# A change to a kernel

A Trainium2 kernel in raw Bass. Each change is traced through the code before it is run; then its result is given, and at the end why.

## The inputs

From the reference program:

~~~python
D_MODEL = 1024
BATCH = 1
SEQ = 1024
DEPTH = 1
DEC_BATCH = 8
DEC_SEQ = 4
PAST_LEN = 4096
PAGE_SIZE = 128
N_Q_HEADS = 8
N_KV_HEADS = 2
Q_PER_KV = N_Q_HEADS // N_KV_HEADS
HEAD_DIM = 64
ATTN_WIDTH = N_Q_HEADS * HEAD_DIM
KV_WIDTH = N_KV_HEADS * HEAD_DIM
CMP_BLOCK = 32
CMP_STRIDE = 16
CMP_RATIO = CMP_BLOCK // CMP_STRIDE
SLC_BLOCK = 64
N_SELECT = 16
WINDOW = 512
WIN_Q_BLOCK = 128
SLC_Q_BLOCK = 64
SSM_WIDTH = D_MODEL // 2
SSM_GROUP = 16
N_SSM_GROUPS = SSM_WIDTH // SSM_GROUP
SSM_STATE = 64
DT_MIN = 1e-3
DT_MAX = 1e-1
N_BUCKETS = 32
MAX_DISTANCE = 128
D_FF = 4 * D_MODEL
IN_SPLITS = (ATTN_WIDTH,) + (KV_WIDTH,) * 6 + (3 * N_Q_HEADS, SSM_WIDTH, D_MODEL, D_MODEL)
IN_WIDTH = sum(IN_SPLITS)
RMS_EPS = 1e-6
NEG_INF = -1e30
TINY = 1e-30
kernel_name = 'nsa_s5_parallel_hybrid_step'
~~~

The reference program's inputs, by name, type and shape:

~~~text
x_prompt: float32 [1, 1024, 1024]
x_sample: float32 [8, 4, 1024]
cache_k_cmp: float32 [1, 320, 128, 2, 64]
cache_v_cmp: float32 [1, 320, 128, 2, 64]
cache_k_slc: float32 [1, 320, 128, 2, 64]
cache_v_slc: float32 [1, 320, 128, 2, 64]
cache_k_win: float32 [1, 8, 512, 2, 64]
cache_v_win: float32 [1, 8, 512, 2, 64]
state_ssm_re: float32 [1, 8, 32, 64]
state_ssm_im: float32 [1, 8, 32, 64]
page_table: int32 [8, 32]
c_prompt: float32 [1, 1024]
c_sample: float32 [8, 1024]
rel_bias: float32 [32, 8]
w_ada: float32 [1, 1024, 6144]
b_ada: float32 [1, 6144]
g_norm_mix: float32 [1, 1024]
g_norm_mlp: float32 [1, 1024]
w_in: float32 [1, 1024, 3864]
cmp_pe: float32 [1, 2, 32, 64]
cmp_w1: float32 [1, 2, 32, 64, 64]
cmp_b1: float32 [1, 2, 64]
cmp_w2: float32 [1, 2, 64, 64]
ssm_lambda_re: float32 [1, 32, 64]
ssm_lambda_im: float32 [1, 32, 64]
ssm_log_dt: float32 [1, 32]
ssm_b_re: float32 [1, 32, 64, 16]
ssm_b_im: float32 [1, 32, 64, 16]
ssm_c_re: float32 [1, 32, 16, 64]
ssm_c_im: float32 [1, 32, 16, 64]
ssm_d: float32 [1, 512]
w_glu: float32 [1, 512, 512]
w_br_attn: float32 [1, 512, 1024]
w_br_ssm: float32 [1, 512, 1024]
w_out: float32 [1, 1024, 1024]
w_ff1: float32 [1, 1024, 4096]
w_ff2: float32 [1, 4096, 1024]
g_final: float32 [1024]
~~~

## The kernel

This version passes the check below. Parts that the changes do not touch are left out, as marked.

~~~python
from contextlib import ExitStack
import numpy as np
import concourse.bass as bass
from concourse import mybir
ALU = mybir.AluOpType
ACT = mybir.ActivationFunctionType
F32 = mybir.dt.float32
F32R = mybir.dt.float32r
I32 = mybir.dt.int32
U32 = mybir.dt.uint32
AXX = mybir.AxisListType.X
P = 128
D = 1024
KD = D // P
T = 1024
TB = T // P
NSEQ, TS = 8, 4
NS = NSEQ * TS
NT = T + NS
SL = NT // 3
HQ, G, R, HD = 8, 2, 4, 64
KVW = G * HD
PAST, PAGE = 4096, 128
NPAGE = PAST // PAGE
NPHYS = 5 * NSEQ * NPAGE // 4
CHK = 16
WIN = 512
# ... lines 28 to 46 left out
def load_wait(eng, sem, n):
    eng.wait_ge(sem, 16 * n)
# ... lines 49 to 53 left out
    def sem(name):
        taken.append(nc.alloc_semaphore(name=f"{name}_{stage}"))
        return taken[-1]
# ... lines 57 to 67 left out
def stage_inputs(nc, e):
    NBLK = ADA_EARLY // 4
    with ExitStack() as c:
        sb = lambda n, s, d=F32: c.enter_context(nc.sbuf_tensor(n, s, d))
        sem = stage_semaphores(nc, c, "in")
# ... lines 73 to 114 left out
        def _(act):
# ... lines 116 to 143 left out
            for k in range(KD // 2):
                act.activation(e.hT[:, k, 0:T], e.hT[:, k, 0:T], ACT.Identity, bias=e.mod[:, k, 0:1], scale=amp[:, k, 0:1]).then_inc(modulated, 1)
# ... lines 146 to 203 left out
        def _(dve):
# ... lines 205 to 239 left out
            for k in range(KD // 2, KD):
                dve.tensor_scalar(e.hT[:, k, 0:T], e.hT[:, k, 0:T], amp[:, k, 0:1], e.mod[:, k, 0:1], ALU.mult, ALU.add).then_inc(modulated, 1)
# ... lines 242 to 249 left out
def stage_ssm(nc, e):
# ... lines 251 to 253 left out
    with ExitStack() as c:
        sb = lambda n, s, d=F32: c.enter_context(nc.sbuf_tensor(n, s, d))
        sem = stage_semaphores(nc, c, "ssm")
# ... lines 257 to 264 left out
        big = sb("big", [P, 4 * NT])
# ... lines 266 to 314 left out
        S = {n: sem(n) for n in names}
# ... lines 316 to 391 left out
        def _(pe):
# ... lines 393 to 409 left out
            for i in range(LC + 1):
                if i >= 2:
                    pe.wait_ge(S["u_kept"], i - 1)
                for k in range(KD):
                    if i < LC:
                        mm = pe.matmul(bank[6 + i % 2], e.hT[:, k, 0:T].rearrange("p (c k) -> p c k", k=LC)[:, :, i], wu[:, k, :],
                                       start=(k == 0), stop=(k == KD - 1))
                        continue
                    for t in range(TS):
                        mm = pe.matmul(bank[6 + i % 2][32 * t:32 * t + NSEQ, :], e.hT[:, k, T:NT].rearrange("p (n t) -> p n t", t=TS)[:, :, t],
# ... lines 420 to 444 left out
            def inputs(half):
                for ci in range(2):
                    for jj in range(H8):
                        j = half * H8 + jj
# ... lines 449 to 556 left out
        def _(act):
# ... lines 558 to 615 left out
            for b in range(LC):
                act.wait_ge(S["z_turned"], b + 1)
                act.activation(zT[:, :, 0:T].rearrange("p q (c k) -> p q c k", k=LC)[:, :, :, b],
                               bank[6 + b % 2][:, :].rearrange("p (q c) -> p q c", q=4), ACT.Copy).then_inc(S["z_kept"], 1)
            act.wait_ge(S["z_turned"], LC + 1)
            for k in range(TS):
                ins = act.activation(zT[:, :, T:NT].rearrange("p q (n t) -> p q n t", t=TS)[:, :, :, k],
# ... lines 623 to 629 left out
        def _(dve):
# ... lines 631 to 733 left out
            for half in range(2):
                j0 = half * H8
                jj = slice(j0, j0 + H8)
                dve.wait_ge(S["g_turned"], 4 * half + 4)
# ... lines 738 to 741 left out
                dve.wait_ge(S["inputs_done"], half + 1)
# ... lines 743 to 755 left out
                if half:
# ... lines 757 to 769 left out
                dve.wait_ge(S["states_scanned"], half + 1)
# ... lines 771 to 789 left out
def table_steps(nc, e, sb, sem):
# ... lines 791 to 798 left out
    bias_table_loaded, masked_row_set, onehot_loaded, bias_products, line_kept, lines_stored, bias_tiles_loaded, cleared, near_bias_kept, cmp_weights_loaded, cmp_rows_loaded, pe_turned, cmp_bias_kept, cmp_bias_products, pages_loaded, row_index_step, queries_laid = (sem(n) for n in (
        "bias_table_loaded", "masked_row_set", "onehot_loaded", "bias_products", "line_kept", "lines_stored", "bias_tiles_loaded", "cleared", "near_bias_kept", "cmp_weights_loaded", "cmp_rows_loaded", "pe_turned", "cmp_bias_kept", "cmp_bias_products",
        "pages_loaded", "row_index_step", "queries_laid"))
    rb = nc.dram_tensor("bias_lines", (P, HQ, BW), F32, kind="Internal").ap()
    bank = e.bank
    line_ap = lambda off, ap: bass.AP(tensor=rb.tensor, offset=off, ap=ap)
    def loads(sp):
        sp.dma_start(tab[0:NB, :], e.rel_bias).then_inc(bias_table_loaded, 16)
        sp.dma_start(oh[:, :], e.onehot_in).then_inc(onehot_loaded, 16)
        for kv in range(2):
            sp.dma_start(perow[:, kv, :], e.cmp_pe[0, kv].rearrange("(a s) d -> a (s d)", s=2)).then_inc(cmp_rows_loaded, 16)
            sp.dma_start(b1row[:, kv, :], e.cmp_b1[:, kv, :]).then_inc(cmp_rows_loaded, 16)
        for kv in range(2):
            for j in range(2):
                sp.dma_start(e.w1T[:, kv, :, j, :], e.cmp_w1[0, kv, 16 * j:16 * j + 16].rearrange("(a s) d e -> (s d) a e", s=2))\
                  .then_inc(cmp_weights_loaded, 16)
            sp.dma_start(e.w2[:, kv, :], e.cmp_w2[0, kv]).then_inc(cmp_weights_loaded, 16)
        for sub in range(8):
            sp.dma_start(ptab[sub:P:8, :], bass.AP(tensor=e.page_table.tensor, offset=0, ap=[[1, 16], [16, 2 * NSEQ]]),
                         allow_slow_non_contiguous=True).then_inc(pages_loaded, 16)
    def store_line(sp, q):
        sp.wait_ge(line_kept, 1)
        sp.dma_start(rb[32 * q:32 * q + 32].rearrange("p h w -> h p w"), line[:, None, :].to_broadcast([HQ, 32, BW])).then_inc(lines_stored, 16)
    def spread(sp, m):
# ... lines 823 to 835 left out
    def loaded(sp):
        load_wait(sp, bias_tiles_loaded, 2 + 4 * 7)
        load_wait(sp, cmp_weights_loaded, 6)
    def clear(pool):
        pool.memset(e.bnew[:, :, :], NEG).then_inc(cleared, 1)
        pool.memset(e.qbd[:, :, :], 0.0).then_inc(cleared, 1)
    def queries(pool):
        pool.wait_ge(cleared, 2)
        for g in range(G):
            for r in range(R):
                a = (g * R + r) * TS
                ins = pool.tensor_copy(e.qbd[g * HD:(g + 1) * HD, :, a:a + TS],
                                       e.qT[g * HD:(g + 1) * HD, r, T:NT].rearrange("p (n t) -> p n t", t=TS))
                ins.then_inc(queries_laid, 1)
                pool.wait_ge(queries_laid, g * R + r + 1)
    def lines(pe):
# ... lines 852 to 860 left out
        for kv in range(2):
            mm = pe.transpose(bank[7][:, 256 + kv * 16:256 + kv * 16 + 16], perow[:, kv, :], e.ident[0:16, 0:16])
        mm.then_inc(pe_turned, 1)
    def compressor_bias(pe):
# ... lines 865 to 868 left out
        for kv in range(2):
            o = bank[6][0:HD, kv:kv + 1]
            for x in range(16):
                pe.matmul(o, e.w1T[:, kv, x % 8, x // 8, :], peT[:, kv, x:x + 1], start=(x == 0), stop=False)
            mm = pe.matmul(o, b1row[:, kv, :], e.ones[0:1, 0:1], start=False, stop=True)
        mm.then_inc(cmp_bias_products, 1)
    def near_bias(act):
# ... lines 876 to 878 left out
    def mask_row(dve):
        dve.memset(tab[NB:NB + 1, :], NEG).then_inc(masked_row_set, 1)
    def keep_line(dve):
# ... lines 882 to 885 left out
    def keep_compressor_bias(dve):
        dve.wait_ge(cmp_bias_products, 1)
        for kv in range(2):
            dve.tensor_copy(e.cbias[:, kv:kv + 1], bank[6][0:HD, kv:kv + 1]).then_inc(cmp_bias_kept, 1)
    def rows(dve):
        load_wait(dve, pages_loaded, 8)
        dve.tensor_copy(pf[:, :], ptab[:, :]).then_inc(row_index_step, 1)
        dve.wait_ge(row_index_step, 1)
# ... lines 894 to 914 stand in the diff
        h_hi, h_split, w_hi, w_split, products, kept, turned, rows_kept, values_laid, ones_set = (sem(n) for n in (
            "h_hi", "h_split", "w_hi", "w_split", "products", "kept", "turned", "rows_kept", "values_laid", "ones_set"))
        w_loaded = [sem(f"w_loaded{i}") for i in range(2)]
        rows_stored = [sem(f"rows_stored{i}") for i in range(2)]
        block = c.enter_context(nc.Block())
        win = e.w_in[0].rearrange("(k p) n -> p k n", p=P)
# ... lines 921 to 926 left out
        def loads_of(x):
            return sum(2 if NK <= y < NK + R else 1 for y in range(x % 2, x + 1, 2))
        @block.sync
        def _(sp):
            prompt_out = (e.p_k_cmp, e.p_v_cmp, e.p_k_slc, e.p_v_slc, e.p_k_win, e.p_v_win)
            sample_out = (e.s_k_cmp, e.s_v_cmp, e.s_k_slc, e.s_v_slc, e.s_k_win, e.s_v_win)
            for x in range(NX):
                if x >= 2:
                    sp.wait_ge(products, 3 * (x - 1))
                if NK <= x < NK + R:
                    for g in range(G):
                        a = Q0 + (g * R + x - NK) * HD
                        sp.dma_start(arena[:, x % 2, :, g * HD:(g + 1) * HD], win[:, :, a:a + HD]).then_inc(w_loaded[x % 2], 16)
                else:
                    a = KV0 + ROWS_OF[x] * KVW if x < NK else GN0
# ... lines 942 to 946 left out
                if 4 <= x < 4 + NK:
# ... lines 948 to 950 left out
                    first = 0 if i < 4 else TB - WIN // P
                    sp.dma_start(prompt_out[i][0, 0].rearrange("(b p) g d -> p b (g d)", p=P), rows[:, j % 2, first:TB, :]).then_inc(rows_stored[j % 2], 16)
                    if i < 4:
                        sp.dma_start(sample_out[i][0].rearrange("n t g d -> (n t) (g d)"), rows[0:NS, j % 2, TB, :]).then_inc(rows_stored[j % 2], 16)
                    else:
                        sp.dma_start(sample_out[i][0, :, WIN - TS:WIN].rearrange("n t g d -> n t (g d)"),
                                     rows[0:NS, j % 2, TB, :]).then_inc(rows_stored[j % 2], 16)
                if x >= 7:
                    t_spread(sp, x - 7)
            for i in range(2):
                load_wait(sp, rows_stored[i], NK)
            t_loaded(sp)
        @block.gpsimd
        def _(pool):
            t_clear(pool)
            pool.memset(e.vslc[:, :, HD:2 * HD], 1.0).then_inc(ones_set, 1)
            pool.memset(e.vwin[:, :, HD:2 * HD], 1.0).then_inc(ones_set, 1)
            for b, (j, dst) in enumerate(((1, e.vslc), (3, e.vwin))):
                pool.wait_ge(rows_kept, 3 * (j + 1))
# ... lines 970 to 975 stand in the diff
        def _(pe):
            for x in range(NX):
                if x == 2:
                    t_lines(pe)
                if x == 8:
                    t_compressor_bias(pe)
                pe.wait_ge(w_split, x + 1)
                for s in range(3):
# ... lines 984 to 990 left out
                if 1 <= x <= NK:
                    j = x - 1
                    pe.wait_ge(kept, 3 * (j + 1))
                    held = turn_in[:, j // 2, :] if j % 2 and j < 4 else turn_in[:, j % 2, :] if j >= 4 else e.kT[:, j // 2, :]
                    for b, (t0, t1) in enumerate(batches):
# ... lines 996 to 1001 left out
                        mm.then_inc(turned, 1)
        @block.scalar
        def _(act):
# ... lines 1005 to 1012 left out
            for x in range(NX):
                for s in range(3):
# ... lines 1015 to 1017 left out
                    if x >= NK + R:
                        ins = act.activation(e.gates[:, third(s)], src[0:3 * HQ, 0:SL], ACT.Sigmoid)
                    elif x >= NK:
                        ins = act.activation(e.qT[:, x - NK, third(s)], src[:, 0:SL], ACT.Copy, scale=HD ** -0.5)
                    elif x in (0, 2):
                        ins = act.activation(e.kT[:, x // 2, third(s)], src[:, 0:SL], ACT.Copy)
                    else:
                        if x >= 4:
                            act.wait_ge(turned, 3 * (2 * (x - 4) + 2))
                        ins = act.activation(turn_in[:, x // 2 if x < 4 else x % 2, third(s)], src[:, 0:SL], ACT.Copy)
# ... lines 1028 to 1033 left out
        def _(dve):
# ... lines 1035 to 1044 left out
            for x in range(1, NX):
                if x == 2:
                    t_keep_line(dve)
                if x == 3:
                    t_rows(dve)
                if x == 8:
                    t_keep_compressor_bias(dve)
                if x < NX - 1:
                    weights_lo(x + 1)
                if x <= NK:
                    j = x - 1
                    if j >= 2:
                        load_wait(dve, rows_stored[j % 2], 2 * (j // 2))
                        if j in (3, 5):
                            dve.wait_ge(values_laid, 3 * (j // 2))
                    for b, (t0, t1) in enumerate(batches):
                        n = valid(t0)
                        dve.wait_ge(turned, 3 * j + b + 1)
# ... lines 1063 to 1075 stand in the diff
        xlo = sb("x_lo", [P, 8, 512], F32R)
        low = sb("low", [HD, 512])
        hid = sb("hid", [HD, G, 256])
        w1hi = sb("w1_hi", [P, 2, 8, 2, HD], F32R)
        w1lo = nc.alloc_sbuf_tensor_at("w1_lo", [P, 2, 8, 2, HD], F32R, offset=e.at_w1)
        pages_landed = [sem(f"pages_landed{i}") for i in range(2)]
        prompt_rows_landed = [sem(f"prompt_rows_landed{i}") for i in range(2)]
        (w1_hi_set, w1_split, regrouped, turned, hi_kept, lo_kept, pairs_done, low_kept, sums_done, hidden_done, outputs_done, outputs_kept,
         hidden_cleared) = (sem(n) for n in (
            "w1_hi_set", "w1_split", "regrouped", "turned", "hi_kept", "lo_kept", "pairs_done", "low_kept", "sums_done", "hidden_done", "outputs_done",
            "outputs_kept", "hidden_cleared"))
        block = c.enter_context(nc.Block())
        bank = e.bank
        rows = [x.rearrange("a b (c s) g d -> (a b c) (s g d)", s=CHK) for x in (e.cache_k_cmp, e.cache_v_cmp)]
        by_group = lambda t: t.rearrange("p (g c) -> p g c", g=G)
# ... lines 1091 to 1096 stand in the diff
        def regrouping(i, half):
            return (byg[:, i % 2, half, :, :, :].rearrange("p g s d -> p s g d"),
                    raw[:, i % 2, half, :].rearrange("p (s g d) -> p s g d", g=G, d=HD))
# ... lines 1100 to 1128 stand in the diff
                o = bank[6 + i % 2]
                if kv == 0:
                    for g in range(G):
                        mm = pe.matmul(o[g * HD:(g + 1) * HD, 0:C], e.w2[:, 0, :], hid[:, g, 0:C], start=True, stop=True)
                else:
                    for half in range(max(C // P, 1)):
                        m = min(C, P)
                        for g in range(G):
                            a = half * P + g * HD
                            mm = pe.matmul(o[0:m, a:a + HD], hid[:, g, half * P:half * P + m], e.w2[:, 1, :], start=True, stop=True)
                mm.then_inc(outputs_done, 1)
# ... lines 1140 to 1149 stand in the diff
                    for g in range(G):
                        s = 2 * (2 * sp2 + a)
# ... lines 1152 to 1158 stand in the diff
            for i in range(NI):
                C, kv = NCK[i], i % 2
                out = bank[4 + i % 2][:, 0:G * C]
                if i >= 2:
                    pe.wait_ge(sums_done, i - 1)
                for sp in range(8):
                    if sp % 2 == 0:
                        pe.wait_ge(lo_kept, first[i] + (sp // 2 + 1) * NH[i])
                    hi, lo = (w[:, kv, sp, :, :].rearrange("p j e -> p (j e)") for w in (w1hi, w1lo))
                    x = slice(0, G * C)
# ... lines 1169 to 1173 left out
                    if i + 1 < NI and NH[i + 1] == 1 and sp % 2 == 1:
                        turn(i + 1, sp // 2)
                    if i + 1 < NI and NH[i + 1] == 2 and sp % 2 == 1:
# ... lines 1177 to 1180 left out
            second(NI - 1)
        def move(i, b, dst):
            m, half, sp2 = min(NCK[i], P), b % NH[i], b // NH[i]
            src = bank[(first[i] + b) % 4][:, 0:4 * m].rearrange("p (a g c) -> p a g c", a=2, g=G)
            to = dst[:, 2 * sp2:2 * sp2 + 2, 0:G * NCK[i]].rearrange("p a (g c) -> p a g c", g=G)[:, :, :, half * P:half * P + m]
            return src, to
        @block.scalar
        def _(act):
            def keep_hi(i, b):
                act.wait_ge(turned, first[i] + b + 1)
                if i >= 1 and b % NH[i] == 0:
                    act.wait_ge(pairs_done, 4 * (i - 1) + b // NH[i] + 1)
                src, to = move(i, b, xhi)
                act.activation(to, src, ACT.Copy).then_inc(hi_kept, 1)
            def keep_low(i):
                C = NCK[i]
                act.wait_ge(pairs_done, 4 * (i + 1))
                if i >= 1:
                    act.wait_ge(sums_done, i)
                act.activation(low[:, 0:G * C], bank[4 + i % 2][HD:P, 0:G * C], ACT.Copy).then_inc(low_kept, 1)
            def hidden(i):
                C = NCK[i]
# ... lines 1203 to 1209 stand in the diff
                    keep_low(i - 2)
                n = 4 * NH[i] if i < NI else 0
                for b in range(n):
                    keep_hi(i, b)
                    if b == n // 2 - 1:
                        if i >= 2:
                            hidden(i - 2)
                if i == NI:
                    hidden(NI - 2)
            keep_low(NI - 1)
            hidden(NI - 1)
        @block.vector
        def _(dve):
            def keep_lo(i, b):
                dve.wait_ge(hi_kept, first[i] + b + 1)
                src, to = move(i, b, xlo)
                dve.tensor_tensor(to, src, move(i, b, xhi)[1], ALU.subtract).then_inc(lo_kept, 1)
            def sums(i):
                C = NCK[i]
                dve.wait_ge(low_kept, i + 1)
                if i >= 1:
                    dve.wait_ge(outputs_done, i)
# ... lines 1232 to 1243 stand in the diff
                    ins = dve.tensor_copy(e.kcT[:, n, :], o[:, 0:C])
                else:
                    ins = dve.tensor_copy(e.vc[:, n, :, :], o[:, 0:2 * P].rearrange("p (h f) -> p h f", h=2))
                ins.then_inc(outputs_kept, 1)
# ... lines 1248 to 1254 stand in the diff
                if i >= 3:
                    keep(i - 3)
                for b in range(n):
                    if b == 0 and i >= 2:
                        sums(i - 2)
                    keep_lo(i, b)
                if i == NI:
                    sums(NI - 2)
            keep(NI - 2)
            sums(NI - 1)
            keep(NI - 1)
# ... lines 1266 to 1277 left out
def stage_prompt(nc, e):
# ... lines 1279 to 1286 left out
    assert NADA == len(ada_at)
# ... lines 1288 to 1322 left out
    with ExitStack() as c:
        sb = lambda n, s, d=F32: c.enter_context(nc.sbuf_tensor(n, s, d))
        sem = stage_semaphores(nc, c, "prompt")
        gT = sb("gT", [P, TB, 3 * HQ])
        pr = sb("pr", [P, NPR, T])
# ... lines 1328 to 1334 left out
        klo = sb("k_lo", [P, 2, G, T], F32R)
        kst = sb("k_stack", [P, 2, G, T], F32R)
        q_hi, q_lo, q_crossed, k_hi, k_ready, k_cleared, k_crossed = (sem(n) for n in ("q_hi", "q_lo", "q_crossed", "k_hi", "k_ready", "k_cleared", "k_crossed"))
        (gates_turned, gates_kept, scores_done, dve_chain, maxima_done, exps_done, reciprocals_done, scaled, cmp_scaled, turned, turned_kept,
         values_done, outputs_kept) = (sem(n) for n in (
            "gates_turned", "gates_kept", "scores_done", "dve_chain", "maxima_done", "exps_done", "reciprocals_done", "scaled", "cmp_scaled", "turned",
# ... lines 1341 to 1356 left out
        def _(sp):
# ... lines 1358 to 1367 left out
            for j in range(NADA):
                if j % R == 2 and j // R + 1 < TB:
                    cross(j // R + 1)
                if j >= 2:
                    sp.wait_ge(turned, number["ada", j - 2] + 1)
                a = (ADA_EARLY + j) * P
                sp.dma_start(wada[:, j % 2], e.w_ada[0].rearrange("(k p) n -> p k n", p=P)[:, :, a:a + P]).then_inc(ada_loaded[j % 2], 16)
                if j == 2 * R:
                    sp.dma_start(gscr, e.gates[:, T:NT]).then_inc(gates_stored, 16)
                if 3 * R <= j < 3 * R + NSEQ:
                    load_wait(sp, gates_stored, 1)
                    n = j - 3 * R
                    for br in range(3):
                        sp.dma_start(e.gd[32 * (n % 4):32 * (n % 4) + 32, n // 4, br:br + 1],
                                     bass.AP(tensor=gscr.tensor, offset=br * HQ * NS + n * TS, ap=[[NS, HQ], [1, TS]]),
# ... lines 1383 to 1385 left out
        def _(pe):
# ... lines 1387 to 1422 left out
            def turn(u):
# ... lines 1424 to 1428 left out
                for y in range(-(-tiles[u] // 4)):
# ... lines 1430 to 1432 left out
                    mm.then_inc(turned, 1)
# ... lines 1434 to 1456 left out
            for s in range(NU + LAG + 4):
# ... lines 1458 to 1464 left out
                if v in ada_at:
                    x = ada_at[v]
                    load_wait(pe, ada_loaded[x % 2], x // 2 + 1)
                    ada_products(pe, free_bank(number["ada", x])[:, 0:P], wada[:, x % 2], e.scT).then_inc(turned, 1)
                if v - 2 in ada_at:
# ... lines 1470 to 1472 left out
                    ada_sums(pe, b[:, 0:NC9], partial[:, :], e).then_inc(turned, 1)
# ... lines 1474 to 1514 left out
        def _(act):
            def copies(u):
                n = U[u][5] // HQ if is_cmp(u) else P
                for y in range(-(-tiles[u] // 4)):
                    t0, t1 = 4 * y, min(4 * y + 4, tiles[u])
                    x = number["turn", u, y]
                    act.wait_ge(turned, x + 1)
# ... lines 1522 to 1532 left out
            act.activation(kst[0:HD, :, 0, :], e.kT[0:HD, :, 0:T], ACT.Copy).then_inc(k_hi, 1)
            for s in range(NU + LAG + 5):
# ... lines 1535 to 1537 left out
                if v in ada_at:
                    g = number["ada", ada_at[v]]
                    act.wait_ge(turned, g + 1)
                    act.activation(partial[:, :], turn_bank(g)[:, 0:P], ACT.Copy).then_inc(turned_kept, 1)
                if v - 2 in ada_at:
                    f = ADA_EARLY + ada_at[v - 2]
                    g = number["mod", ada_at[v - 2]]
                    act.wait_ge(turned, g + 1)
# ... lines 1546 to 1551 left out
                if s < NU:
                    act.wait_ge(maxima_done, s + 1)
                    if s >= NPR:
                        act.wait_ge(turned, turned_after[s - NPR])
# ... lines 1556 to 1562 left out
        def _(dve):
# ... lines 1564 to 1572 left out
            dve.tensor_copy(kst[HD:P, :, 1, :], e.kT[HD:P, :, 0:T]).then_inc(k_hi, 1)
            dve.wait_ge(k_hi, 2)
            for br in range(2):
                for g in range(G):
                    h = slice(g * HD, (g + 1) * HD)
                    dve.tensor_tensor(klo[h, br, g, :], e.kT[h, br, 0:T], kst[h, br, g, :], ALU.subtract).then_inc(k_ready, 1)
            def maxima(u):
                qb, r, br, g, lo, n = U[u]
                dve.wait_ge(scores_done, u + 1)
                if br == CMP:
                    w = n // HQ
                    c0 = max(0, 8 * qb - 9)
                    rows = cmp_score(u).rearrange("p g (r n) -> p g r n", r=R)
                    near = rows[:, :, :, c0:w]
                    link(dve.tensor_tensor(near, near, e.bc[:, :, c0 - (8 * qb - 9):16].rearrange("p (g r) c -> p g r c", g=G), ALU.add))
                    link(dve.tensor_reduce(cmax[:, :, :], rows, AXX, ALU.max))
                    dve.tensor_tensor(rows, rows, cmax[:, :, :].unsqueeze(3).to_broadcast([P, G, R, w]), ALU.subtract).then_inc(maxima_done, 1)
# ... lines 1590 to 1625 left out
def stage_decode(nc, e):
    NR = 8
    NBAT, M = 2, 4
    W = PAST + NS
    BLK = 64
    NBK = PAST // BLK
# ... lines 1632 to 1635 left out
    with ExitStack() as c:
        sb = lambda n, s, d=F32: c.enter_context(nc.sbuf_tensor(n, s, d))
        sem = stage_semaphores(nc, c, "decode")
        ring_own = sb("ring", [P, NR - 1, CHK, KVW])
        spare = e.bt[:, :, :].rearrange("p h x -> p (h x)").rearrange("p (s x) -> p s x", s=CHK)
# ... lines 1641 to 1675 left out
        rows = [x.rearrange("a b (c s) g d -> (a b c) (s g d)", s=CHK) for x in (e.cache_k_slc, e.cache_v_slc)]
# ... lines 1677 to 1694 left out
        def _(pool):
            for x in range(NBAT * 16):
                kv, b, half, m = x // 16, x // 8 % 2, x // 4 % 2, x % 4
                if 8 <= x < 24:
                    pool.wait_ge(keys_turned, KG * ((x - 8) // 8) + M * (4 * half + 4) + m + 1)
                elif x >= 24:
                    pool.wait_ge(values_read, 4 * half + m + 1)
                col = 2 * (M * b + m) + half
                pool.indirect_dma_start(ring[x % NR].rearrange("p s x -> p (s x)"), None, rows[kv],
                                        bass.IndirectOffsetOnAxis(ap=e.rowidx[:, col:col + 1], axis=0)).then_inc(ring_landed[x % NR], 16)
        @block.tensor
        def _(pe):
            def keys(b, y):
                for m in range(M):
# ... lines 1709 to 1711 left out
                    elif (y - 1) % 4 == 0:
# ... lines 1713 to 1732 left out
            def turn(b, y):
# ... lines 1734 to 1738 left out
                for t in range(4 * y, min(4 * y + 4, NTL)):
# ... lines 1740 to 1742 left out
                    elif t < TSLC:
# ... lines 1744 to 1752 left out
            for b in range(NBAT):
# ... lines 1754 to 1759 left out
                for i in range(2):
                    mm = pe.matmul(bank[4][:, 256 + 32 * i:288 + 32 * i], q4, e.kT[:, i, T:NT], start=True, stop=True)
# ... lines 1762 to 1770 left out
            for b in range(NBAT):
# ... lines 1772 to 1778 left out
                def add(m, v, t, k=P, first=False):
                    return pe.matmul(bank[6][32 * m:32 * m + 32, 0:P], wt(t)[0:k, 32 * m:32 * m + 32], v, start=first, stop=False,
                                     skip_group_check=True)
                for half in range(2):
                    for m in range(M):
                        add(m, e.vc[:, M * b + m, half, :], TCMP + half, first=half == 0)
# ... lines 1785 to 1793 left out
                for half in range(2):
                    for s in range(CHK):
                        for m in range(M):
                            x = 16 + 8 * b + 4 * half + m
                            if s == 0:
                                load_wait(pe, ring_landed[x % NR], x // NR + 1)
                            mm = add(m, ring[x % NR][:, s, :], TSLC + CHK * half + s)
                            if s == CHK - 1:
# ... lines 1802 to 1844 left out
        def _(dve):
# ... lines 1846 to 1861 left out
            def first_scores(b):
# ... lines 1863 to 1866 left out
                link(tt(Ss[b][:, PAST:W], bank[4][:, 256:288], e.bnew[:, b, :], ALU.add))
# ... lines 1868 to 1908 left out
            def tail_bias(b):
                dve.wait_ge(scores_kept, GRP * (b + 1))
                last = Ss[b][:, PAST // 2:PAST].rearrange("p (s c) -> p s c", c=P)[:, :, P - 8:P]
                link(tt(last, last, e.btail[:, :].rearrange("p (c s) -> p s c", s=CHK), ALU.add))
            def selected(b, half):
                v = Ss[b][:, half * PAST // 2:(half + 1) * PAST // 2].rearrange("p (s j c) -> p s j c", s=CHK, c=4)
                k = scs[b][:, half * 32:half * 32 + 32].unsqueeze(1).unsqueeze(3).to_broadcast([P, CHK, 32, 4])
# ... lines 1916 to 1920 left out
            def outputs(b):
# ... lines 1922 to 1924 left out
                for g in range(G):
                    h = slice(g * HD, (g + 1) * HD)
                    dst = e.oT[h, :, T + 16 * b:T + 16 * b + 16].rearrange("p r (m t) -> p r m t", t=TS)
# ... lines 1928 to 1986 left out
TOK = (0, 346, 702, NT)
PAIR = ("attn", "ssm")
def stage_tail(nc, e):
# ... lines 1990 to 1998 left out
    M = T - TOK[2]
    rows = lambda tb: P if tb < TB else NS
    groups = ((0, 1), (2, 3, 4), (5, 6, 7, 8))
    with ExitStack() as c:
        sem = stage_semaphores(nc, c, "tail")
        names = iter(range(99))
        place = lambda o, shape, d=F32: nc.alloc_sbuf_tensor_at(f"tail{next(names)}", shape, d, offset=o)
        RAW, WIDE = KD * NT * 4, KD * (NT + NSH) * 4
# ... lines 2007 to 2013 left out
        assert at_ring >= nc.sbuf_base and nc.sbuf_top >= at_lo
# ... lines 2015 to 2018 left out
        rstd = place(at_temps, [P, NT])
        sqn = place(at_temps + NT * 4, [P, 2, 356])
        cb = place(at_temps + NT * 4 + 2848, [P, 2, NSH])
        tmp = place(at_temps + NT * 4 + 2944, [P, NS])
        amp = place(at_temps + NT * 4 + 3072, [P, KD, NC9])
        ohi, olo, shi, slo = (place(at_parts + i * RAW // 2, [P, 4, NT], F32R) for i in range(4))
        ahi, alo = (place(at_parts + i * RAW, [P, KD, NT], F32R) for i in range(2))
        hhi, hlo = place(at_hi, [P, KD, NT], F32R), place(at_lo, [P, KD, NT], F32R)
        xT = place(at_hi, [P, KD, NT])
        mixT = place(at_mix, [P, KD, NT])
        nhi, nlo = (place(o, [P, KD, NT + NSH], F32R) for o in (at_lo, at_mix))
# ... lines 2030 to 2064 left out
        def _(sp):
            for x in range(NLOAD):
# ... lines 2067 to 2085 left out
                elif x < MLP0:
# ... lines 2087 to 2097 left out
            for g in groups:
                for tb in g:
# ... lines 2100 to 2102 left out
                    sp.dma_start(out, yrow[0:rows(tb), tb, :]).then_inc(e.y_stored[tb % 3], 16)
# ... lines 2104 to 2106 left out
        def _(pe):
# ... lines 2108 to 2114 left out
            def down(x, s):
# ... lines 2116 to 2122 left out
                elif u:
                    pe.wait_ge(root, u)
                gemm(bank[4 + u % 4][:, 0:width(s)], x, ahi, alo, tok(s), every).then_inc(downs, 1)
            def turn(i):
                tb, part = turns[i]
                n = rows(tb)
# ... lines 2129 to 2185 left out
            for s in range(3):
                for x in (LAST, LAST + 1):
# ... lines 2188 to 2195 left out
                    elif x == LAST:
# ... lines 2197 to 2203 left out
        def _(act):
# ... lines 2205 to 2209 left out
            def parts_hi(s):
                for raw, hi, _ in sources:
                    act.activation(hi[:, :, tok(s)], raw[:, :, tok(s)], ACT.Copy).then_inc(o_hi, 1)
# ... lines 2213 to 2228 left out
            def norm_in(v):
# ... lines 2230 to 2238 left out
                a, m = TOK[s], min(width(s), T - TOK[s])
                ins = act.activation(nhi[:, f, NSH + a:NSH + a + m], xT[:, f, a:a + m], ACT.Copy, scale=amp[:, f, 0:1])
                if s == 2:
                    act.wait_ge(scaled_samples, f + 1)
                    ins = act.activation(nhi[:, f, NSH + T:NSH + NT], tmp[:, :], ACT.Copy)
# ... lines 2244 to 2250 left out
            def relu(u):
# ... lines 2252 to 2254 left out
                m = min(width(s), T - TOK[s])
# ... lines 2256 to 2266 left out
            def square_rows(i):
                tb, part = turns[i]
                n, w = rows(tb), (ROWS[part][1] - ROWS[part][0]) * P
# ... lines 2270 to 2275 left out
            def finish(g):
# ... lines 2277 to 2281 left out
                for tb in groups[g]:
                    if tb % 2:
                        n = rows(tb)
# ... lines 2285 to 2351 left out
        def _(dve):
            def parts_lo(s):
                for i, (raw, hi, lo) in enumerate(sources):
                    dve.wait_ge(o_hi, 2 * s + i + 1)
                    dve.tensor_tensor(lo[:, :, tok(s)], raw[:, :, tok(s)], hi[:, :, tok(s)], ALU.subtract).then_inc(o_split, 1)
# ... lines 2357 to 2369 left out
            def add(done, u, b, f, s, gate_at, added):
                a, m = TOK[s], min(width(s), T - TOK[s])
# ... lines 2372 to 2377 left out
                if s == 2:
# ... lines 2379 to 2381 left out
                    ins = dve.tensor_tensor(xT[:, f, T:NT], xT[:, f, T:NT], tmp[:, :], ALU.add)
                ins.then_inc(added, 1)
            def norm_lo(v):
                f, s = v // 3, v % 3
                a, m = TOK[s], min(width(s), T - TOK[s])
# ... lines 2387 to 2392 left out
                if s == 2:
                    ins = dve.tensor_tensor(nlo[:, f, NSH + T:NSH + NT], tmp[:, :], nhi[:, f, NSH + T:NSH + NT], ALU.subtract)
                ins.then_inc(n_split, 1)
            def chained_samples(f):
                dve.tensor_tensor(by_token(tmp[:, :]), by_token(xT[:, f, T:NT]), wide(amp[:, f, 1:NC9]), ALU.mult).then_inc(scaled_samples, 1)
# ... lines 2398 to 2423 left out
            def keep_rows(i):
                tb, part = turns[i]
                n, (k0, k1) = rows(tb), ROWS[part]
# ... lines 2427 to 2429 left out
            def finish(g):
# ... lines 2431 to 2440 left out
                for tb in groups[g]:
                    if tb % 2 == 0:
                        n = rows(tb)
# ... lines 2444 to 2510 left out
            for s in range(3):
                for f in (6, 7):
# ... lines 2513 to 2517 left out
                    elif f == 6:
# ... lines 2519 to 2524 left out
def stages(nc, e):
    kept = ExitStack()
    e.ossmT = kept.enter_context(nc.sbuf_tensor("ossmT", [P, SSM // P, NT], F32, side="right"))
    with nc.sbuf_tensor("hT", [P, KD, NT], F32, side="right") as hT:
        e.hT = hT
        with nc.sbuf_tensor("wu", [P, KD, SSM], F32, side="right") as wu:
            e.wu = wu
            with nc.sbuf_tensor("xT", [P, KD, NT], F32, side="right") as xT:
# ... lines 2533 to 2537 left out
        sb = lambda n, s, d=F32: attn.enter_context(nc.sbuf_tensor(n, s, d))
        e.qT = sb("qT", [P, R, NT])
        e.kT = sb("kT", [P, 2, NT])
        e.vslc = sb("vslc", [P, TB, 3 * HD])
        e.vwin = sb("vwin", [P, TB, 3 * HD])
        e.vnew = sb("vnew", [NS, 2, KVW])
        e.gates = sb("gates", [3 * HQ, NT])
# ... lines 2545 to 2551 left out
        e.rowidx = sb("rowidx", [P, NSEQ * 2], U32)
        e.kcp = sb("kcp", [P, T // CHK])
        e.vcp = sb("vcp", [T // CHK, 3 * HD])
        e.kcT = sb("kcT", [P, NSEQ, 256])
        e.vc = sb("vc", [P, NSEQ, 2, KVW])
        weights = ExitStack()
        sb2 = lambda n, s, d=F32: weights.enter_context(nc.sbuf_tensor(n, s, d))
# ... lines 2559 to 2565 stand in the diff
            with weights:
                stage_compress(nc, e)
            e.oT = outer.enter_context(nc.sbuf_tensor("oT", [P, R, NT], F32, side="right"))
            stage_prompt(nc, e)
            stage_decode(nc, e)
        stage_tail(nc, e)
    kept.close()
def build(nc, ins, outs):
    e = Env()
    (e.x_prompt, e.x_sample, e.cache_k_cmp, e.cache_v_cmp, e.cache_k_slc, e.cache_v_slc, e.cache_k_win, e.cache_v_win,
# ... lines 2576 to 2583 left out
    e.g_final_row = g_final
    with ExitStack() as c:
        sb = lambda n, s, d=F32: c.enter_context(nc.sbuf_tensor(n, s, d))
        e.ps = c.enter_context(nc.psum_tensor("ps", [P, 8 * 512], F32))
        e.bank = [e.ps[:, 512 * i:512 * (i + 1)] for i in range(8)]
        sem = lambda n: c.enter_context(nc.semaphore(n))
# ... lines 2590 to 2595 stand in the diff
        e.ones = e.consts[:, C_ONES:C_ONES + P]
        e.condsum = e.consts[:, C_CSUM:C_CSUM + NC9]
        e.eps = e.consts[:, C_EPS:C_EPS + 1]
        e.winmask = e.consts[:, C_WINM:C_WINM + P]
        e.sumr = e.consts[:, C_SUMR:C_SUMR + P]
        e.winhead = e.consts[:, C_WINH:C_WINH + TS]
# ... lines 2602 to 2605 left out
        e.h_keep = nc.dram_tensor("h_keep", (P, KD, NT), F32, kind="Internal").ap()
        e.x_keep = nc.dram_tensor("x_keep", (P, KD, NT), F32, kind="Internal").ap()
        stages(nc, e)
def plan_consts():
    parts, at = {}, 0
# ... lines 2611 to 2621 left out
    put("cmprow", (k[:, None] >= CHK * 2 - 1).astype(np.float32))
    i, t = np.arange(P)[:, None], np.arange(P)[None, :]
    same = (i // 32 == t // 32) & ((i // 16) % 2 == (t // 16) % 2) & (i % 4 == t % 4)
# ... lines 2625 to 2634 left out
def one_hot():
# ... lines 2636 to 2644 left out
    return np.concatenate([out, out[:, ::-1]], axis=1)
_INS = ['x_prompt', 'x_sample', 'cache_k_cmp', 'cache_v_cmp', 'cache_k_slc', 'cache_v_slc', 'cache_k_win', 'cache_v_win',
# ... lines 2647 to 2650 left out
_OUTS = [(1, T, D), (NSEQ, TS, D)] + [(1, 1, T, G, HD)] * 4 + [(1, 1, WIN, G, HD)] * 2 + [(1, 1, SG, SP)] * 2 \
    + [(1, NSEQ, TS, G, HD)] * 4 + [(1, NSEQ, WIN, G, HD)] * 2 + [(1, NSEQ, SG, SP)] * 2
def kernel(**inputs):
# ... lines 2654 to 2659 left out
    arrays["in_consts"] = np.concatenate([a for _, a in _PARTS.values()], axis=1)
# ... lines 2661 to 2667 left out
~~~

## The check

Each version is built for the chip and then run in the instruction-level simulator with its race detector on. The run must end, and the outputs must be finite and agree with the reference within bounds. A version can fail by a data race, a semaphore race, a deadlock, NaN or inf, wrong values, a read of memory that it has not written, or a refusal by the build. The simulator fills memory that was never written with NaN and refuses most reads of bytes that still belong to an earlier tile. The race detector takes semaphore waits and drains, with what follows from them, as order. Queue order serves between TensorE's matmuls and transposes, except in the row-tile case below; on another engine it does not order a compute instruction's write after an earlier compute instruction's read, whatever the distance. It also counts as data races, when nothing orders them, two engines on one PSUM bank and 32-partition quadrant, reads included; two matmuls from different row tiles of one tiling mode into one bank and quadrant; and two Pool instructions in which different Q7 cores both read or both write the same 16 partitions, the cores being counted from each operand's start partition. A wait on an engine's compute instruction covers its earlier compute instructions. Most reads of SBUF or PSUM bytes last written under another tensor's name are refused, padding included.

## Change 1, to the kernel above

~~~diff
--- before.py
+++ after.py
@@ -894,21 +894,26 @@
         dve.tensor_scalar(pf[:, :], pf[:, :], 8.0, e.consts[:, C_SUB:C_SUB + 1], ALU.mult, ALU.add).then_inc(row_index_step, 1)
         dve.wait_ge(row_index_step, 2)
         dve.tensor_copy(e.rowidx[:, :], pf[:, :]).then_inc(row_index_step, 1)
-    return loads, store_line, spread, loaded, clear, queries, lines, compressor_bias, near_bias, mask_row, keep_line, keep_compressor_bias, rows
+    def rows_ready(pool):
+        pool.wait_ge(row_index_step, 3)
+    return loads, store_line, spread, loaded, clear, queries, lines, compressor_bias, near_bias, mask_row, keep_line, keep_compressor_bias, rows, rows_ready
 ROWS_OF = (2, 3, 4, 5, 0, 1)
 def stage_project(nc, e):
     NK, NX = len(ROWS_OF), len(ROWS_OF) + R + 1
     with ExitStack() as c:
         sb = lambda n, s, d=F32: c.enter_context(nc.sbuf_tensor(n, s, d))
         sem = stage_semaphores(nc, c, "proj")
+        e.at_pages = nc.sbuf_base
+        turn_in = sb("turn_in", [P, 2, NT])
+        rows = sb("rows", [P, 2, TB + 1, KVW])
+        assert nc.sbuf_base >= e.at_pages + 2 * CHK * KVW * 4
+        first_pages = nc.alloc_sbuf_tensor_at("first_pages", [P, 2, CHK * KVW], F32, offset=e.at_pages)
         hhi = sb("h_hi", [P, KD, NT], F32R)
         at_raw = nc.sbuf_base
         arena = sb("w_raw", [P, 2, KD, P])
         whi = sb("w_hi", [P, 2, KD, P], F32R)
-        turn_in = sb("turn_in", [P, 2, NT])
-        rows = sb("rows", [P, 2, TB + 1, KVW])
         (t_loads, t_store_line, t_spread, t_loaded, t_clear, t_queries, t_lines, t_compressor_bias, t_near_bias, t_mask_row, t_keep_line,
-         t_keep_compressor_bias, t_rows) = table_steps(nc, e, sb, sem)
+         t_keep_compressor_bias, t_rows, t_rows_ready) = table_steps(nc, e, sb, sem)
         at_h = nc.sbuf_usable_end // 32 * 32 - (SSM // P) * NT * 4 - KD * NT * 4
         wlo = nc.alloc_sbuf_tensor_at("w_lo", [P, 2, KD, P], F32R, offset=at_raw)
         hlo = nc.alloc_sbuf_tensor_at("h_lo", [P, KD, NT], F32R, offset=at_h)
@@ -970,6 +975,15 @@
                 for g in range(G):
                     pool.tensor_copy(dst[:, :, 2 * g * HD:(2 * g + 1) * HD], rows[:, j % 2, 0:TB, g * HD:(g + 1) * HD]).then_inc(values_laid, 1)
                 pool.tensor_copy(e.vnew[:, b, :], rows[0:NS, j % 2, TB, :]).then_inc(values_laid, 1)
+            for i in range(2):
+                load_wait(pool, rows_stored[i], NK)
+            pool.wait_ge(turned, 3 * NK)
+            pool.wait_ge(values_laid, 6)
+            t_rows_ready(pool)
+            key_rows = e.cache_k_cmp.rearrange("a b (c s) g d -> (a b c) (s g d)", s=CHK)
+            for half in range(2):
+                pool.indirect_dma_start(first_pages[:, half, :], None, key_rows,
+                                        bass.IndirectOffsetOnAxis(ap=e.rowidx[:, half:half + 1], axis=0)).then_inc(e.first_pages_landed, 16)
             pool.wait_ge(kept, 3 * (NK + R))
             t_queries(pool)
         @block.tensor
@@ -1063,13 +1077,15 @@
                         dve.tensor_copy(rows[0:n, j % 2, t0:t1, :],
                                         bank[4 + (3 * j + b) % 2][0:n, 0:(t1 - t0) * P].rearrange("p (t n) -> p t n", n=P)).then_inc(rows_kept, 1)
 def stage_compress(nc, e):
-    NI = 2 + 2 * NSEQ
-    NCK = [T // CHK] * 2 + [PAST // CHK] * (2 * NSEQ)
-    NH = [1] * 2 + [2] * (2 * NSEQ)
+    NPG = 2 * NSEQ
+    NI = NPG + 2
+    NCK = [PAST // CHK] * NPG + [T // CHK] * 2
+    NH = [2] * NPG + [1] * 2
     first = [sum(4 * h for h in NH[:i]) for i in range(NI + 1)]
     with ExitStack() as c:
         sb = lambda n, s, d=F32: c.enter_context(nc.sbuf_tensor(n, s, d))
         sem = stage_semaphores(nc, c, "cmp")
+        assert nc.sbuf_base == e.at_pages
         raw = sb("raw", [P, 2, 2, CHK * KVW])
         byg = sb("byg", [P, 2, 2, G, CHK, HD])
         xhi = sb("x_hi", [P, 8, 512], F32R)
@@ -1091,6 +1107,7 @@
         @block.sync
         def _(sp):
             for i, src in enumerate((e.p_k_cmp, e.p_v_cmp)):
+                sp.wait_ge(turned, first[NPG + i - 1])
                 for g in range(G):
                     sp.dma_start(byg[0:T // CHK, i, 0, g, :, :], src[0, 0].rearrange("(c s) g d -> c s g d", s=CHK)[:, :, g, :])\
                       .then_inc(prompt_rows_landed[i], 16)
@@ -1100,29 +1117,30 @@
         @block.gpsimd
         def _(pool):
             def gather(i):
-                n, kv = (i - 2) // 2, i % 2
-                if i >= 4:
-                    pool.wait_ge(regrouped, 2 * (i - 3))
+                n, kv = i // 2, i % 2
+                if i >= 2:
+                    pool.wait_ge(regrouped, 2 * (i - 1))
                 for half in range(2):
                     col = 2 * n + half
                     pool.indirect_dma_start(raw[:, i % 2, half, :], None, rows[kv],
                                             bass.IndirectOffsetOnAxis(ap=e.rowidx[:, col:col + 1], axis=0)).then_inc(pages_landed[i % 2], 16)
-            for i in range(2):
-                load_wait(pool, prompt_rows_landed[i], 2)
-            gather(2)
-            gather(3)
-            for i in range(2, NI):
-                load_wait(pool, pages_landed[i % 2], 2 * (i // 2))
-                pool.wait_ge(turned, first[i - 1])
+            gather(1)
+            for i in range(NPG):
+                if i == 0:
+                    load_wait(pool, e.first_pages_landed, 2)
+                else:
+                    load_wait(pool, pages_landed[i % 2], 2 * (i // 2 + i % 2))
+                if i >= 2:
+                    pool.wait_ge(turned, first[i - 1])
                 for half in range(2):
                     dst, src = regrouping(i, half)
                     pool.tensor_copy(dst, src).then_inc(regrouped, 1)
-                if i + 2 < NI:
+                if i + 2 < NPG:
                     gather(i + 2)
         @block.tensor
         def _(pe):
             def second(i):
-                n, kv, C = (i - 2) // 2, i % 2, NCK[i]
+                kv, C = i % 2, NCK[i]
                 pe.wait_ge(hidden_done, i + 1)
                 if i >= 2:
                     pe.wait_ge(outputs_kept, i - 1)
@@ -1140,10 +1158,10 @@
             def turn(i, b):
                 m = min(NCK[i], P)
                 y, half, sp2 = first[i] + b, b % NH[i], b // NH[i]
-                if b == 0 and i < 2:
-                    load_wait(pe, prompt_rows_landed[i], 2)
+                if b == 0 and i >= NPG:
+                    load_wait(pe, prompt_rows_landed[i % 2], 2)
                 elif b == 0:
-                    pe.wait_ge(regrouped, 2 * (i - 1))
+                    pe.wait_ge(regrouped, 2 * (i + 1))
                 if y >= 4:
                     pe.wait_ge(lo_kept, y - 3)
                 for a in range(2):
@@ -1152,7 +1170,7 @@
                         o = (a * G + g) * m
                         mm = pe.transpose(bank[y % 4][:, o:o + m], byg[0:m, i % 2, half, g, s:s + 2, :].rearrange("p s d -> p (s d)"), e.ident[0:m, 0:m])
                 mm.then_inc(turned, 1)
-            for b in range(4):
+            for b in range(4 * NH[0]):
                 turn(0, b)
             pe.wait_ge(hidden_cleared, 1)
             pe.wait_ge(w1_split, 1)
@@ -1203,7 +1221,7 @@
                 act.wait_ge(sums_done, i + 1)
                 act.activation(hid[:, :, 0:C - 1], hid[:, :, 0:C - 1], ACT.Silu, bias=e.cbias[:, i % 2:i % 2 + 1]).then_inc(hidden_done, 1)
             act.activation(w1hi[:, :, :, :, :], e.w1T[:, :, :, :, :], ACT.Copy).then_inc(w1_hi_set, 1)
-            for b in range(4):
+            for b in range(4 * NH[0]):
                 keep_hi(0, b)
             for i in range(1, NI + 1):
                 if i >= 2:
@@ -1232,12 +1250,12 @@
                 dve.tensor_tensor(hid[:, :, 0:C - 1], by_group(bank[4 + i % 2][0:HD, 0:G * C])[:, :, 0:C - 1],
                                   by_group(low[:, 0:G * C])[:, :, 1:C], ALU.add).then_inc(sums_done, 1)
             def keep(i):
-                n, kv, C = (i - 2) // 2, i % 2, NCK[i]
+                n, kv, C = i // 2, i % 2, NCK[i]
                 dve.wait_ge(outputs_done, i + 1)
                 o = bank[6 + i % 2]
-                if i == 0:
+                if i == NPG:
                     ins = dve.tensor_copy(e.kcp[:, :], o[:, 0:C])
-                elif i == 1:
+                elif i == NPG + 1:
                     for g in range(G):
                         ins = dve.tensor_copy(e.vcp[:, 2 * g * HD:(2 * g + 1) * HD], o[0:C, g * HD:(g + 1) * HD])
                 elif kv == 0:
@@ -1248,7 +1266,7 @@
             dve.memset(hid[:, :, :], 0.0).then_inc(hidden_cleared, 1)
             dve.wait_ge(w1_hi_set, 1)
             dve.tensor_tensor(w1lo[:, :, :, :, :], e.w1T[:, :, :, :, :], w1hi[:, :, :, :, :], ALU.subtract).then_inc(w1_split, 1)
-            for b in range(4):
+            for b in range(4 * NH[0]):
                 keep_lo(0, b)
             for i in range(1, NI + 1):
                 n = 4 * NH[i] if i < NI else 0
@@ -2559,7 +2577,7 @@
         e.at_w1 = nc.sbuf_base
         e.w1T = sb2("w1T", [P, 2, 8, 2, HD])
         e.w2 = sb2("w2c", [HD, 2, HD])
-        e.cbias = sb2("cbias", [HD, 2])
+        e.cbias = sb2("cbias", [HD, 8])
         stage_project(nc, e)
     with outer:
         with attn:
@@ -2590,6 +2608,7 @@
         e.states_stored, e.caches_stored = sem("states_stored"), sem("caches_stored")
         e.wu_loaded = sem("wu_loaded")
         e.x_stored = sem("x_stored")
+        e.first_pages_landed = sem("first_pages_landed")
         e.y_stored = [sem(f"y_stored{i}") for i in range(3)]
         e.consts = sb("consts", [P, NCONST])
         e.ident = e.consts[:, C_IDENT:C_IDENT + P]
~~~

### Trace

1. Hunks in order.
 - `table_steps`: adds `rows_ready`, a Pool wait on `row_index_step` 3.
 - `stage_project`: records `e.at_pages`, moves `turn_in` and `rows` in front of `h_hi`, and lays `first_pages` [P, 2, 2048] over them at `e.at_pages`.
 - Pool in project: waits on `rows_stored`, `turned`, `values_laid` and `row_index_step`, then two gathers into `first_pages` counted on `e.first_pages_landed`.
 - `stage_compress`: page items become 0 to 15 and prompt items 16 and 17; it asserts that the base equals `e.at_pages`.
 - SP: waits on `turned` before loading prompt rows into `byg`.
 - Pool: `gather(0)` is gone, `gather(1)` opens, and item 0 waits on `e.first_pages_landed`.
 - PE, ACT, DVE: indices shift, and the opening loops run `4 * NH[0]`, which is 8.
 - `stages`: `cbias` grows to [HD, 8]. `build`: one kept semaphore.

2. Index rows. `rows_ready` waits for 3. In `rows` the first copy into `pf`, the `tensor_scalar` and the copy into `e.rowidx` each increment once, giving 3, and each later one waits for its predecessor. The gather's read of `e.rowidx[:, half:half + 1]` follows the last of them.

3. Extent of the overlay. `turn_in` is 2*1056*4 = 8448 bytes and `rows` is 2*9*128*4 = 9216 bytes, 17664 together. `first_pages` needs 2*16*128*4 = 16384, so the assertion `nc.sbuf_base >= e.at_pages + 2 * CHK * KVW * 4` holds and `h_hi` is not touched. The `cbias` row grows from 8 to 32 bytes, a small change. `w_lo` still lies over `w_raw` at `at_raw`, which is taken right before `arena`.

4. Can the gathers overwrite live `turn_in` or `rows`? PE reads `turn_in` in transposes and increments `turned` three times for each of six j, so 18 = `3 * NK` covers all of them. ACT's writes precede those reads through `kept`. SP issues two stores per j, three j for each parity: 6 = NK for each `rows_stored[i]`, a full count. Pool's own reads increment `values_laid` 3 per b, so 6 covers both. DVE's last writes of `rows` precede the stores; the SP wait for them is in left-out lines, but a store reading `rows` needs it. No race appears on the printed lines.

5. Could these waits deadlock? SP, PE and DVE reach these totals without the Pool work that now follows; what follows is `t_queries`. The earlier Pool work (`t_clear`, the ones, the values) still comes before. The waits can be met.

6. The allocation in compress. `e.at_pages = nc.sbuf_base` comes before the first sized allocation in project; after that ExitStack closes, the base returns to the end of `cbias`. `raw` is the first tensor of `stage_compress`, so `assert nc.sbuf_base == e.at_pages` can hold. Hence `raw[:, 0, half, :]`, 8192 bytes per half, has exactly the addresses of `first_pages[:, half, :]`.

7. Gather counts. `gather(1)` adds two DMAs to `pages_landed[1]`, and item 1 waits for 2*(0+1) = 2. `gather(2)` is issued at the end of item 0 after `regrouped` 2, and item 2 waits for 2*(1+0) = 2 on `pages_landed[0]`. Item 15 waits for 2*(7+1) = 16 on parity 1, which received eight gathers of two. The next gather of a parity is issued only after the former landed, so counts do not mix.

8. Who writes the bytes item 0 reads? Pool runs `load_wait(pool, e.first_pages_landed, 2)`, then `pool.tensor_copy(dst, src)` with `src` from `regrouping(0, half)`, namely `raw[:, i % 2, half, :]` with i = 0. That is `raw[:, 0, 0, :]` and `raw[:, 0, 1, :]`. The only gather into `raw` before it is `gather(1)`, which fills `raw[:, 1]`. `gather(2)`, the first write of `raw[:, 0]`, comes after these copies. So the bytes were last written by the project stage's DMA into `first_pages`, a separate tensor made by `nc.alloc_sbuf_tensor_at("first_pages", ...)`.
 The time order is sound, but the check states that most reads of bytes last written under another tensor's name are refused. The names here are `first_pages` and `raw`, and no view of `first_pages` is read anywhere. The read is refused at the first regrouping copy.

9. Is this read reached on each schedule? The `i == 0` branch is unconditional, and the wait is met by the two DMAs of 16. Nothing in later hunks substitutes another source, and `regrouping` is unchanged. The finding stands.

10. Prompt loads. For i = 0 SP waits on `turned` `first[15]` = 120, after item 14's last transposes of `byg[:, 0]`; for i = 1 it waits on 128, after item 15. PE issues item 16's turns after item 15's, so no cycle forms. `load_wait(pe, prompt_rows_landed[i % 2], 2)` matches two DMAs (g = 0, 1).

11. Opening turns. PE issues 8 turns of four transposes over four banks; from y = 4 each turn waits on `lo_kept` y-3, which DVE's `keep_lo(0, b)` supplies after ACT's `keep_hi(0, b)`. `turn(0, 0)` waits for `regrouped` 2*(0+1) = 2, the two copies of item 0. Counts agree.

12. Is the hidden tail column still zero? `hid` is cleared once. Page items write columns 0 to 254, prompt items 0 to 62. With prompts last, column 63 carries a page value into `e.kcp` column 63 and `e.vcp` row 63, where earlier it was zero. In the prompt maxima, `e.bc[:, :, c0 - (8 * qb - 9):16]` paired with `c0:w` forces w = 8*qb + 7, at most 63 for qb = 7, so column 63 is not scored. The use of `e.vcp` is in left-out lines, but a width of 63 would skip row 63. This is a lesser doubt and comes later.

13. Weighing. Synchronisation, extents and counts close on the printed lines. The certain fault is in step 8: Pool reads `raw[:, 0, ...]` whose bytes were written only as `first_pages`. It comes at the first item of the compress stage, before the stale column of step 12 could act. The forecast is a refused read of another tensor's bytes.

Verdict before the run: it reads memory that it has not written, or goes out of bounds (chance of passing: 6 in 100).

### Result

The version failed with a data race.

~~~text
RaceCondition: Serialization hazard (Pool instruction with Q7 core 4 reading SBUF partitions 64-79 then Pool instruction with Q7 core 0 reading SBUF partitions 64-79): the earlier instruction completes at semaphore $104 >= 32 and engine Pool has only waited for $104 >= 0 when the current instruction issues; two Q7 cores both reading, or both writing, the same 16 SBUF partitions at the same time can corrupt data and hang the Pool engine (seen on trn2 hardware). Make the Pool engine wait for the earlier instruction's completion before it issues the current one.
Earlier instruction:
I-2128 :  PL DMACopy out=[dt.float32@first_pages_1992_set+2048:[[4096, 128], [1, 2048]]] in=[dt.float32@in_cache_k_cmp_set:[[2048, 2560], [1, 2048]], dt.uint32@rowidx_set+1:[[16, 128], [1, 1]], R[Pool_last_index_2126]] queue=qPoolDynamic mode=Copy oob_is_err=True cce_op=AluOpType.bypass single_packet=False ant_dge_precooked=False  update:S[first_pages_landed]+=16
Current instruction:
I-2139 :  PL TensorCopy wait:S[queries_laid_proj]>=4 out=[dt.float32@qbd_set+16400:[[256, 64], [32, 8], [1, 4]]] in=[dt.float32@qT_set+271360:[[4224, 64], [1, 32]]]  update:S[queries_laid_proj]++1
~~~

## Trying a fix

I-2128 is the second gather into `first_pages`; Q7 core 4 reads partitions 64-79 for it. I-2139 is the g = 1 copy of `t_queries`: its operand starts at partition 64, so core 0 reads 64-79. Pool waits only on `kept` and `queries_laid` between them, never on `first_pages_landed` 32. The change put the gathers ahead of `t_queries`. The repair must separate them: issuing the gathers after `t_queries`, whose every copy is waited for, does so. Compress copies start at partition 0, so cores match there. Step 8's fault is also real by the check's rule: item 0 reads, through `raw`, bytes written as `first_pages`. `regrouping` has to read item 0 under that name.

~~~diff
--- before.py
+++ after.py
@@ -909,4 +909,5 @@
         assert nc.sbuf_base >= e.at_pages + 2 * CHK * KVW * 4
         first_pages = nc.alloc_sbuf_tensor_at("first_pages", [P, 2, CHK * KVW], F32, offset=e.at_pages)
+        e.first_pages = first_pages
         hhi = sb("h_hi", [P, KD, NT], F32R)
         at_raw = nc.sbuf_base
@@ -976,4 +977,6 @@
                     pool.tensor_copy(dst[:, :, 2 * g * HD:(2 * g + 1) * HD], rows[:, j % 2, 0:TB, g * HD:(g + 1) * HD]).then_inc(values_laid, 1)
                 pool.tensor_copy(e.vnew[:, b, :], rows[0:NS, j % 2, TB, :]).then_inc(values_laid, 1)
+            pool.wait_ge(kept, 3 * (NK + R))
+            t_queries(pool)
             for i in range(2):
                 load_wait(pool, rows_stored[i], NK)
@@ -985,6 +988,4 @@
                 pool.indirect_dma_start(first_pages[:, half, :], None, key_rows,
                                         bass.IndirectOffsetOnAxis(ap=e.rowidx[:, half:half + 1], axis=0)).then_inc(e.first_pages_landed, 16)
-            pool.wait_ge(kept, 3 * (NK + R))
-            t_queries(pool)
         @block.tensor
         def _(pe):
@@ -1114,5 +1115,5 @@
         def regrouping(i, half):
             return (byg[:, i % 2, half, :, :, :].rearrange("p g s d -> p s g d"),
-                    raw[:, i % 2, half, :].rearrange("p (s g d) -> p s g d", g=G, d=HD))
+                    (raw[:, i % 2, half, :] if i else e.first_pages[:, half, :]).rearrange("p (s g d) -> p s g d", g=G, d=HD))
         @block.gpsimd
         def _(pool):
~~~

All four query copies complete before either gather issues, and item 0 reads its bytes under the name that wrote them. `gather(2)` still waits for both copies through `regrouped` 2, so reuse as `raw` stays ordered. `kept` does not depend on the moved gathers, so no cycle forms. The risk left is the stale column 63 of the prompt items, which likely goes unused, and left-out lines in the compress pipeline that assume prompt items first. Chance of passing: 76 in 100.

The patched version passed the check.

The passing run bears out that the queue order of gathers and copies was the fault; the patched version was not run on a chip. Calling `t_queries` first cures it and gives up the gathers' overlap with the copies. A wait for both gathers ahead of `t_queries` would also serve. "Pool waits only on `kept` and `queries_laid`" is false: `queries` also has `pool.wait_ge(cleared, 2)`. "All four query copies" is false too: `queries` issues G * R = 8 copies, four for each g, and waits for each of them. The `e.first_pages` hunks were not tested alone.

## Why change 1 failed

The deciding rule is stated by the check and the message: different Q7 cores of two Pool instructions may not both read the same 16 partitions without a wait or an explicit drain that orders them, and the cores are counted from each operand's start partition. The kernel before the change had no gather ahead of `t_queries` in `stage_project`.

A chip may be harmed: the hazard is real on trn2, and the Trainium skill's GPSIMD page says program order does not hold the cores together. That a core reads its own share of the index column rests on the message alone.

The trace in hindsight. Steps 4 and 13 failed. Step 4 examined the gathers only as writers of `turn_in` and `rows`, so its "No race appears on the printed lines" is false. Step 13 repeated this in saying that synchronisation closes on the printed lines. Step 5 is true as an answer on deadlock; it noted that "what follows is `t_queries`", and no step then compared the cores of those copies with the cores of the gathers. The printed operands `e.rowidx[:, half:half + 1]` and `e.qT[g * HD:(g + 1) * HD, r, T:NT]` gave the start partitions, and the wait on `e.first_pages_landed` stood only in `stage_compress`.

Step 8 named a breach of the rule on tensor names, but the failing run stopped before that read, so the refusal was not shown. In the patched version `regrouping` takes item 0 from `e.first_pages`, the name under which its bytes were written. The stale column doubted in step 12 is untouched by the patch, and the patched version passed.

To carry over. When a Pool gather is added in front of Pool copies, count the cores from the start partition of every SBUF operand of the copies and of the gather's index column. Where a different core would read, or write, 16 partitions that a core of the gather reads, or writes, look for a Pool wait or an explicit drain that covers the gather's completion before that copy.
